# A change to a kernel

A Trainium2 kernel in raw Bass. Each change is traced through the code before it is run; then its result is given, and at the end why.

## The inputs

From the reference program:

~~~python
D_MODEL = 1024
BATCH = 1
SEQ = 256
DEPTH = 2
N_A_LAYERS = DEPTH // 2
N_B_LAYERS = DEPTH - N_A_LAYERS
D_RNN = D_MODEL
LRU_BLOCKS = 4
LRU_BLOCK_W = D_RNN // LRU_BLOCKS
CONV_W = 4
LRU_C = 8.0
N_HEADS = 8
HEAD_DIM = D_MODEL // N_HEADS
ROT_DIM = HEAD_DIM // 4
ROPE_THETA = 500000.0
MOBA_BLOCK = 256
MOBA_TOPK = 3
Q_CHUNK = 64
N_EXPERTS = 64
N_GROUPS = 8
TOPK_GROUPS = 4
TOPK_EXPERTS = 8
D_EXPERT = 256
D_SHARED = 256
ROUTED_SCALE = 2.5
MOE_ROW_BLOCK = 256
PLE_DIM = 256
DN_ALPHA = (2 * DEPTH) ** 0.25
DN_BETA = (8 * DEPTH) ** -0.25
LN_EPS = 1e-5
kernel_name = 'yoco_rglru_moba_moe_deepnorm'
~~~

The reference program's inputs, by name, type and shape:

~~~text
x: float32 [1, 256, 1024]
p: float32 [2, 1, 256, 256]
ln_g: float32 [2, 2, 1024]
ln_b: float32 [2, 2, 1024]
a_w_in: float32 [1, 1024, 2048]
a_b_in: float32 [1, 2048]
a_conv_w: float32 [1, 4, 1024]
a_conv_b: float32 [1, 1024]
a_gate_a_w: float32 [1, 4, 256, 256]
a_gate_a_b: float32 [1, 4, 256]
a_gate_i_w: float32 [1, 4, 256, 256]
a_gate_i_b: float32 [1, 4, 256]
a_lambda: float32 [1, 1024]
a_w_out: float32 [1, 1024, 1024]
kv_ln_g: float32 [1024]
kv_ln_b: float32 [1024]
w_kv: float32 [1024, 2048]
b_w_q: float32 [1, 1024, 1024]
b_w_o: float32 [1, 1024, 1024]
router_w: float32 [2, 1024, 64]
router_b: float32 [2, 64]
exp_w_gate: float32 [2, 64, 1024, 256]
exp_w_up: float32 [2, 64, 1024, 256]
exp_w_down: float32 [2, 64, 256, 1024]
sh_w_gate: float32 [2, 1024, 256]
sh_w_up: float32 [2, 1024, 256]
sh_w_down: float32 [2, 256, 1024]
ple_w: float32 [2, 256, 1024]
ple_gate_w: float32 [2, 1024, 1024]
~~~

## The kernel

This version passes the check below. Parts that the changes do not touch are left out, as marked.

~~~python
from contextlib import ExitStack
import numpy as np
import concourse.bass as bass
from concourse import mybir
F32 = mybir.dt.float32
F32R = mybir.dt.float32r
BF16 = mybir.dt.bfloat16
I32 = mybir.dt.int32
ALU = mybir.AluOpType
ACT = mybir.ActivationFunctionType
AX_X = mybir.AxisListType.X
P = 128
D = 1024
KC = D // P
T = 256
TC = T // P
HALF = 512
NH, DH = 8, 128
# ... lines 19 to 22 left out
DE = 256
# ... lines 24 to 26 left out
LAYERS = 2
ALPHA = float((2 * LAYERS) ** 0.25)
LN_EPS = 1e-5
KV_NORM = 2
# ... lines 31 to 33 left out
NJ = T // CAP
OVER = 32
NCOL = NJ * NE + 1
NOBLK = NJ * NE
# ... lines 38 to 46 left out
IN_GROUP = [g for g in range(GROUPS) for _ in range(SIZES[g])]
# ... lines 48 to 61 left out
def rest_counts():
    counts, table = [0] * 4, {}
    for q in range(0, NE, 2):
        if q >= TAIL or IN_GROUP[q] in HALVED:
# ... lines 66 to 78 stand in the diff
TABLE = 4 + OVER + 8
NITER_MIN = 1
NITER_MAX = 1 + OVER // 4
AWAY = 1000.0
UNIT = 2048
NUNITS = 18
# ... lines 85 to 99 left out
def build(nc, xt_d, x_d, pt_d, cst_d, cstb_d, chan_d, rows_d, tab_d, win_d, gates_d, wout_d, shared_d,
          router_d, experts_d, ple_d, pgate_d, wkv_d, wq_d, wo_d, out_d):
    ctx = ExitStack()
    with ctx:
# ... lines 104 to 108 left out
        z = sb("z", [P, TC, D])
        lnp = sb("lnp", [P, 2, D])
        R = sb("scratch", [P, 3, KC, T])
        z_at, lnp_at, scratch_at = (base + i * TC * D * 4 for i in range(3))
        def split(name, shape, offset):
            return nc.alloc_sbuf_tensor_at(name, shape, F32R, offset=offset)
        x_res = sb("x_res", [P, TC, D])
        R2 = sb("scratch2", [P, R2_SIZE])
        xres_at, scratch2_at = base + 3 * TC * D * 4 + KC * T * 4 * 2, base + 4 * TC * D * 4 + KC * T * 4 * 2
        W = sb("weights", [P, NUNITS, UNIT])
        xT = sb("xT", [P, KC, T])
# ... lines 120 to 126 left out
        mv = sb("mv", [P, TC, 2])
        lnv = sb("lnv", [P, TC, 4])
# ... lines 129 to 137 left out
        flat = R[:, :, :, :].rearrange("p a k t -> p (a k t)")
        at = [0]
# ... lines 140 to 155 left out
        ohT = cut_split("onehot_T", [P, T])
        y_hi = split("y_hi", [P, D], xres_at)
        y_lo = split("y_lo", [P, D], xres_at + D * 4)
        wslot = sb("slot_weight", [P, 1])
        routw = flat[:, 4 * D:5 * D].rearrange("p (k e) -> p k e", k=KC)
        rt = flat[:, 5 * D:6 * D].rearrange("p (a c e) -> p a c e", a=8, c=TC)
        shT = flat[:, 4 * D + 2 * P:4 * D + 2 * P + TC * DE].rearrange("p (f c s) -> p f c s", f=FC, c=TC)
# ... lines 163 to 181 left out
        mwT = flat[:, 4 * D:4 * D + 2 * P]
# ... lines 183 to 185 left out
        oT = xT
        tokm = z
        ropet = R2[:, 12 * P:12 * P + 8 * ROT].rearrange("p (a h d) -> p a h d", a=2, h=4)
        prob = R2[:, 0:6 * P].rearrange("p (b n) -> p b n", b=2)
        prT = z[:, :, :].rearrange("p c n -> p (c n)")[:, 0:4 * 3 * P].rearrange("p (b n) -> p b n", b=4)
# ... lines 191 to 196 stand in the diff
        iota = cst[:, C_IOTA:C_IOTA + CAP]
        small = sem("small_loaded")
        x_in = sem("x_loaded")
# ... lines 200 to 203 left out
        out_s = sem("out_stored")
        names = {}
        def S(name):
            if name not in names:
                names[name] = sem(name)
            return names[name]
        loaded_at, loads_of = {}, [0] * NUNITS
        def planned(name, u):
            loads_of[u] += 16
            loaded_at[name] = (u, loads_of[u])
            return u
        def E(s):
            if s == 5:
                return flat
            u = 15 if s == 6 else 3 * s
            return W[:, u:u + 3, :].rearrange("p a n -> p (a n)")
        loaded_at["win0"] = (0, 0)
# ... lines 221 to 227 left out
        def planned_after(L):
            planned(f"ple_{L}", 3)
            for i in range(4):
                planned(f"pg{i}_{L}", 4 + i)
            planned(f"ln2_{L}", 11)
        def planned_shared(L):
            for i in range(3):
                planned(f"sh{i}_{L}", 3 * SHARED_SLOT + i)
# ... lines 236 to 239 left out
        for name, u in (("wk3", 12), ("wq0", 13), ("wq1", 14), ("wq2", 0), ("wq3", 1), ("wv0", 2), ("wv1", 15), ("wv2", 16),
                        ("wv3", 17)):
# ... lines 242 to 246 left out
        def unit(name):
            return W[:, loaded_at[name][0], :]
        def kmajor(name):
            return unit(name).rearrange("p (k n) -> p k n", k=2)
        def arrived(eng, name):
            u, n = loaded_at[name]
            eng.wait_ge(unit_sem[u], n)
# ... lines 254 to 259 stand in the diff
                sums_at[stage, what] = len(sums_at) + 1
# ... lines 261 to 267 stand in the diff
            return W[:, u, :].rearrange("p (k n) -> p k n", k=4)
        def half(h):
            return slice(h * HALF, h * HALF + HALF)
        def own(c):
            return slice(c * P, c * P + P)
# ... lines 273 to 278 left out
        def _(sp):
            def load(name, src):
                sp.dma_start(unit(name), src).then_inc(unit_sem[loaded_at[name][0]], 16)
            def gate_up(L, p, src):
                sp.dma_start(E(SLOT_OF[p])[:, 0:GU], src[:, 0:GU]).then_inc(S(f"gu{p // 2 % 4}_loaded_{L}"), 16)
            def gate_up_part(L, p, src, part, k0, k1):
                ks = slice(k0 * 2 * DE, k1 * 2 * DE)
                sp.dma_start(E(SLOT_OF[p])[:, ks], src[:, ks]).then_inc(S(f"{GATE_UP[part]}{p // 2 % 4}_loaded_{L}"), 16)
            def down(L, p, src):
                sp.dma_start(E(SLOT_OF[p])[:, GU:EXPERT], src[:, GU:EXPERT]).then_inc(S(f"down{p // 2 % 4}_loaded_{L}"), 16)
# ... lines 289 to 298 left out
            sp.dma_start(xT[:, 4:6, :], xt_d[:, 4:6, :]).then_inc(S("xT2_loaded"), 16)
            first_weights(2)
            for i in range(1, 4):
                load(f"win{i}", win_d[i])
# ... lines 303 to 310 left out
            sp.dma_start(x_res[:, :, :], x_d).then_inc(x_in, 16)
# ... lines 312 to 317 left out
            sp.wait_ge(S("sums"), sums_at["mix0", "t2"])
            sp.wait_ge(S("mix_mm"), 2)
            expert(0, 0)
            def expert_loop(L):
# ... lines 322 to 375 left out
                load(f"ple_{L}", ple_d[L])
                load(f"ln2_{L}", rows_d[(4 * L + 2) * D:(4 * L + 4) * D].rearrange("(a l) -> a l", a=1).broadcast_to([P, 2 * D]))
                for i in range(4):
                    load(f"pg{i}_{L}", pgate_d[L, i])
# ... lines 380 to 382 left out
            for i in range(3):
                load(f"sh{i}_0", shared_d[0, i])
# ... lines 385 to 387 left out
            for i in range(3):
                load(f"wk{i}", wkv_d[0, i])
            last = sp.value_load(tab[0:1, 0, 0, TABLE - 2:TABLE - 1], min_val=NITER_MIN - 1, max_val=NITER_MAX - 1)
            sp.wait_ge(S("down_mm_0"), last * 4 + (2 * GROUPS + 2))
            load("wk3", wkv_d[0, 3])
            load("wq0", wq_d[0])
            load("wq1", wq_d[1])
            load("wq2", wq_d[2])
# ... lines 396 to 405 stand in the diff
            sp.wait_ge(S("x2_out"), TC * 2)
            expert(1, 2)
            sp.wait_ge(S("q_mm"), TC * 2)
            for i in range(3):
                load(f"sh{i}_1", shared_d[1, i])
# ... lines 411 to 413 left out
            sp.wait_ge(S("value_mm"), NH)
            gate_up(1, 4, experts_d[1, 4])
            sp.wait_ge(S("mix_mm"), 2 * MIX)
# ... lines 417 to 428 stand in the diff
            def mm(out, lhsT, rhs, first, last, shared_bank=False):
                return nc.tensor.matmul(out, lhsT, rhs, start=first, stop=last, skip_group_check=shared_bank)
            def bank(b, n=HALF):
                return PS[:, b, 0:n]
            pe.wait_ge(S("pads0"), 1)
            for _ in range(5):
                mm(bank(0, T), z[:, 0, 0:P], z[:, 0, 0:T], True, True)
            for b in range(KC):
                if b == 1:
                    pe.wait_ge(S("win0_2_loaded"), 16)
                elif b and b % 2 == 0:
                    arrived(pe, f"win{b // 2}")
# ... lines 441 to 443 left out
                for k in range(KC):
                    if b == 0 and k % 2 == 0:
                        pe.wait_ge(S(f"xT{k // 2}_loaded"), 16)
                    if b == 0 and k % 4 == 0:
                        pe.wait_ge(S(f"win0_{k // 4}_loaded"), 16)
                    m = mm(bank(4 + b % 4, T), w[:, b % 2, k, :], xT[:, k, :], k == 0, k == KC - 1)
                m.then_inc(S("xb_mm"), 1)
            def gates(b):
                if b == 0:
                    arrived(pe, "gates0")
                    arrived(pe, "gates1")
# ... lines 455 to 458 left out
                for g in range(2):
                    w = unit(f"gates{g}").rearrange("p (n c d) -> p n c d", n=4, c=2)
                    for cc in range(2):
                        m = mm(PS[:, b % 4, g * T:g * T + T], w[:, n, cc, dc * P:dc * P + P],
                               xc[:, 2 * n + cc, :], cc == 0, cc == 1)
                m.then_inc(S("gate_mm"), 1)
            def y_block(b):
                if b % 2 == 0:
                    arrived(pe, f"win{4 + b // 2}")
# ... lines 468 to 472 left out
                for k in range(KC):
                    m = mm(bank(4 + b % 4, T), w[:, b % 2, k, :], xT[:, k, :], k == 0, k == KC - 1)
# ... lines 475 to 480 left out
            def product(L, b, lhs, weight):
                for k in range(4):
                    m = mm(bank(b), lhs[:, k, :], weight[:, k, :], k == 0, k == 3)
                m.then_inc(S("mix_mm"), 1)
            def mix(L):
                A, C, B, E = (mix_bank(L, c, h) for c in range(TC) for h in range(2))
                for i in range(4):
                    arrived(pe, f"{('wout', 'wo')[L]}{i}")
                pe.wait_ge(*(S("hy"), 4) if L == 0 else (S("oT_out"), 2))
                product(L, A, mix_lhs(L, 0, 0), mix_weight(L, 0, 0))
                pe.wait_ge(S("sums"), sums_at[f"mix{L}", "t1"])
                pe.wait_ge(S("sums"), sums_at[f"mix{L}", "s1"])
                product(L, C, SUM[0], weight_sum(L, 0))
                pe.wait_ge(S("sums"), sums_at[f"mix{L}", "t2"])
                pe.wait_ge(S("sums"), sums_at[f"mix{L}", "s2"])
                product(L, B, SUM[1], weight_sum(L, 1))
                pe.wait_ge(S("first_out"), L + 1)
                for k in range(4):
                    m = mm(bank(A), mix_lhs(L, 0, 1)[:, k, :], mix_weight(L, 1, 0)[:, k, :], False, k == 3, True)
                m.then_inc(S("mix_mm"), 1)
                pe.wait_ge(S("sums"), sums_at[f"mix{L}", "e"])
                for k in range(4):
                    m = mm(bank(C), SUM[3][:, k, :], mix_weight(L, 1, 1)[:, k, :], False, k == 3, True)
                m.then_inc(S("mix_mm"), 1)
                pe.wait_ge(S("sums"), sums_at[f"mix{L}", "t3"])
                product(L, E, SUM[2], mix_weight(L, 0, 1))
            def last_mix(L, i):
                if i == 0:
                    pe.wait_ge(S("sums"), sums_at[f"mix{L}", "t4"])
                for k in range(4):
                    m = mm(bank(6 + i, T), mix_lhs(L, 1, 1)[:, k, :], mix_weight(L, 0, 0)[:, k, i * T:i * T + T],
                           k == 0, k == 3)
                m.then_inc(S(("mix_front", "mix_mm")[i]), 1)
            def turn(src, c, b, done, ready=None, count=0):
                for j in range(2):
                    if ready:
                        pe.wait_ge(S(ready), count + j)
                    for k in range(4):
                        m = nc.tensor.transpose(PS[:, b + j, k * P:k * P + P],
                                                src[:, c, (4 * j + k) * P:(4 * j + k + 1) * P], ident)
                    m.then_inc(S(done), 1)
            def ple(L, c, h):
                for k in range(2):
                    m = mm(bank(4 + 2 * c + h), ptk[:, k, own(c)], kmajor(f"ple_{L}")[:, k, half(h)], k == 0, k == 1)
                return m
            def moe(L):
                def router(c):
                    pe.wait_ge(S("xT_out"), 12 * L + 2 * c + 2)
                    for k in range(KC):
                        m = mm(PS[:, 4 + 2 * c, 0:NE], xT[:, k, own(c)], routw[:, k, L * NE:L * NE + NE], k == 0, k == KC - 1)
                    m.then_inc(S("logit_mm"), 1)
                def residual(c, h):
                    mm(bank(2 * c + h), cst[:, C_AI:C_AI + P], x_res[:, c, half(h)], True, False, True)
# ... lines 534 to 572 left out
                def last_scatter(c, h):
                    mm(bank(2 * c + h), ohT[:, own(c)], y_hi[:, half(h)], False, False, True)
                    mm(bank(2 * c + h), ohT[:, own(c)], y_lo[:, half(h)], False, True, True).then_inc(S(f"summed_{L}"), 1)
# ... lines 576 to 608 left out
                def expert_group(g, it, b, slots, loads, first=False, own_gather=False, next_gather=False,
# ... lines 610 to 683 left out
                    for h in range(2):
                        for f in range(FC):
                            for s, slot in enumerate(slots):
                                r = s * rows
                                m = mm(PS[r:r + rows, 4 + h, :], hT[:, f, r:r + rows],
                                       E(slot)[:, GU + f * D + h * HALF:GU + f * D + h * HALF + HALF],
                                       f == 0, f == FC - 1, True)
                        m.then_inc(S(f"down_mm_{L}"), 1)
                    if first:
# ... lines 693 to 713 left out
                arrived(pe, f"ple_{L}")
                pe.wait_ge(S("ple_in"), 16 * L + 16)
                ple(L, 1, 0)
                pe.wait_ge(S(f"y_out_{L}"), n * 4 + 2 * GROUPS)
# ... lines 718 to 748 stand in the diff
                for k in ks:
                    m = mm(bank(b), lhs[:, k, own(c)], kmajor(f"{name}{k // 2}")[:, k % 2, half(h)], k == 0, k == KC - 1)
                if KC - 1 in ks:
                    m.then_inc(S(done), 1)
            def heads(c, b, count):
                pe.wait_ge(S("rope"), count)
                turn(tokm, c, b, "heads_mm")
            for i in range(4):
                arrived(pe, f"wk{i}")
# ... lines 758 to 764 stand in the diff
            pe.wait_ge(S("xT_out"), 8 + 4)
            pe.wait_ge(S("hT_out"), 2 * KC)
            project(hkT, "wk", 1, 0, 2, "k_mm")
            heads(0, 0, 2)
            project(hkT, "wk", 1, 1, 3, "k_mm")
            for i in range(4):
                arrived(pe, f"wq{i}")
            project(xT, "wq", 0, 0, 4, "q_mm")
            heads(1, 2, 4)
            project(xT, "wq", 0, 1, 5, "q_mm")
            project(xT, "wq", 1, 0, 6, "q_mm")
            heads(0, 4, 6)
            project(xT, "wq", 1, 1, 7, "q_mm")
            def values_in(h, c, ks):
                project(hkT, "wv", c, h, 2 * h + c, "v_mm", ks)
            def head_scores(h):
# ... lines 781 to 783 left out
                mm(PS[:, b, 0:P], qT[:, h, 0:P], kT[:, h, 0:P], True, False, True)
                mm(PS[:, b, 0:P], ident_b, causal_b, False, True, True)
                mm(PS[:, b, P:3 * P], qT[:, h, P:T], kT[:, h, :], True, False, True)
                mm(PS[:, b, 2 * P:3 * P], ident_b, causal_b, False, True, True).then_inc(S("score_mm"), 1)
# ... lines 788 to 795 left out
            def head_values(h):
                b, o = (h // 2) % 2, (h % 2) * T
# ... lines 798 to 847 left out
        def _(act):
            def a(out, in_, f, **kw):
                return nc.scalar.activation(out, in_, f, **kw)
            for j in (0, 1, 3):
                act.dma_start(xT[:, 2 * j:2 * j + 2, :], xt_d[:, 2 * j:2 * j + 2, :]).then_inc(S(f"xT{j}_loaded"), 16)
            act.dma_start(chan[:, :], chan_d).then_inc(S("chan_loaded"), 16)
            def load_norm(n):
                act.dma_start(lnp[:, :, :], rows_d[2 * n * D:2 * (n + 1) * D].rearrange("(a l e) -> a l e", a=1, l=2)
                              .broadcast_to([P, 2, D])).then_inc(S("norm_loaded"), 16)
# ... lines 857 to 867 left out
            act.dma_start(rb[:, :, :], rows_d[8 * D:8 * D + LAYERS * NE].rearrange("(a l e) -> a l e", a=1, l=LAYERS)
                          .broadcast_to([P, LAYERS, NE])).then_inc(small, 16)
# ... lines 870 to 889 left out
            def deviation(q, c):
                act.wait_ge(S("norm_var"), TC * q + c + 1)
                a(lnv[:, c, 0:1], mv[:, c, 1:2], ACT.Sqrt, bias=eps[:, 0:1]).then_inc(S("norm_sd"), 1)
            def copy_xT(n, c, b):
                for j in range(2):
                    act.wait_ge(S("xT_mm"), 4 * n + 2 * c + j + 1)
                    a(xT[:, 4 * j:4 * j + 4, own(c)], PS[:, b + j, :].rearrange("p (k s) -> p k s", k=4), ACT.Copy
                      ).then_inc(S("xT_out"), 1)
            def first_product(L):
                act.wait_ge(S("mix_mm"), MIX * L + 1)
                a(joint, PS[:, mix_bank(L, 0, 0), :], ACT.Copy).then_inc(S("first_out"), 1)
            def moe(L):
                def rounded(c):
# ... lines 903 to 905 left out
                    a(x_hi[:, c, :], x_res[:, c, :], ACT.Copy).then_inc(S("x_hi"), 1)
                def scores(c):
                    act.wait_ge(S("logit_mm"), 2 * L + c + 1)
                    a(score[:, c, :], PS[:, 4 + 2 * c, 0:NE], ACT.Sigmoid).then_inc(S("scored"), 1)
# ... lines 910 to 919 left out
                def gathered(q, bank_no):
                    a(xg[:, 2 * q:2 * q + 2, :].rearrange("p k s -> p (k s)"), PS[:, bank_no, :], ACT.Copy
                      ).then_inc(S(f"gathered_{L}"), 1)
                for q, b in enumerate((6, 5, 7, 4)):
# ... lines 924 to 926 left out
                a(mwT, PS[:, 4, 0:2 * P], ACT.Copy).then_inc(S("rank_t_out"), 1)
                def expert_group(g, it, b, first=False, own_gather=False, next_gather=False):
# ... lines 929 to 933 left out
                    if not first:
# ... lines 935 to 941 left out
                    for h in range(2):
                        act.wait_ge(S(f"down_mm_{L}"), g * 2 + h + 1)
                        a(y_hi[:, half(h)], PS[:, 4 + h, :], ACT.Copy, scale=wslot[:, 0:1]
# ... lines 945 to 948 left out
                        act.wait_ge(S("table"), 1 * L + 1)
                        act.dma_start(ptk[:, :, :], pt_d[:, L]).then_inc(S("ple_in"), 16)
                n = act.value_load(tab[0:1, L, 0, TABLE - 1:TABLE], min_val=NITER_MIN, max_val=NITER_MAX)
# ... lines 952 to 972 stand in the diff
                      scale=chan[:, V_KG + k:V_KG + k + 1], bias=chan[:, V_KB + k:V_KB + k + 1]).then_inc(S("hT_out"), 1)
            def tokens_out(n, mm_done, done, c, h, b):
                act.wait_ge(S(mm_done), n)
                a(tokm[:, c, half(h)], PS[:, b, :], ACT.Copy).then_inc(S(done), 1)
            def heads_out(n, dst, c, b, done):
                act.wait_ge(S("heads_mm"), n)
                a(dst[:, 0:4, own(c)], PS[:, b, :].rearrange("p (k s) -> p k s", k=4), ACT.Copy).then_inc(S(done), 1)
            def values_out(n, h, c):
# ... lines 981 to 989 stand in the diff
            tokens_out(2, "k_mm", "copied", 0, 1, 1)
            tokens_out(3, "k_mm", "copied", 1, 0, 2)
# ... lines 992 to 1009 left out
            def turned(h):
# ... lines 1011 to 1013 left out
                a(prT[:, h % 4, :], PS[:, 6 + h % 2, 0:3 * P], ACT.Copy).then_inc(S("probT_out"), 1)
            def heads_done(j):
                act.wait_ge(S("value_mm"), 2 * j + 2)
                a(oT[:, 2 * j:2 * j + 2, :].rearrange("p k t -> p (k t)"), PS[:, j % 2, :], ACT.Copy
# ... lines 1018 to 1038 left out
            act.dma_start(routw, router_d).then_inc(S("router_loaded"), 16)
            turned(7)
            for j in range(1, 4):
# ... lines 1042 to 1049 stand in the diff
            nc.gpsimd.memset(pads[:, :, 0:3], 0.0).then_inc(S("pads0"), 1)
            nc.gpsimd.memset(eps[:, :], LN_EPS).then_inc(S("pads0"), 1)
            nc.gpsimd.memset(onesr[:, :], 1.0).then_inc(S("pads0"), 1)
# ... lines 1053 to 1056 left out
        def _(dve):
            count = [0]
            def step(ins):
                link(dve, chain, count, ins)
# ... lines 1061 to 1064 left out
            step(v.tensor_scalar(lam[:, 2, :], lam[:, 1, :], 2.0, None, ALU.add))
            step(v.reciprocal(lam[:, 2, :], lam[:, 2, :]))
            step(v.tensor_tensor(lam[:, 2, :], lam[:, 2, :], lam[:, 1, :], ALU.mult))
            step(v.tensor_tensor(lam[:, 3, :], lam[:, 2, :], lam[:, 2, :], ALU.mult))
            step(v.tensor_scalar(lam[:, 4, :], lam[:, 3, :], 1.0 / 17, 1.0 / 15, ALU.mult, ALU.add))
            for m in (13, 11, 9, 7, 5, 3, 1):
                step(v.tensor_tensor(lam[:, 4, :], lam[:, 4, :], lam[:, 3, :], ALU.mult))
                step(v.tensor_scalar(lam[:, 4, :], lam[:, 4, :], 1.0 / m, None, ALU.add))
            step(v.scalar_tensor_tensor(lam[:, 4, :], lam[:, 4, :], 2.0, lam[:, 2, :], ALU.mult, ALU.mult))
            step(v.tensor_scalar(lam[:, 3, :], chan[:, V_LAM:V_LAM + KC], -1.0, 0.0, ALU.mult, ALU.max))
            step(v.tensor_tensor(lam[:, 4, :], lam[:, 4, :], lam[:, 3, :], ALU.add))
            v.tensor_scalar(lam[:, 5, :], lam[:, 4, :], LRU_C / 2, None, ALU.mult).then_inc(S("lam_ready"), 1)
            for b in range(KC):
                dve.wait_ge(S("xb_out"), b + 1)
                x4 = pads[:, b % 4, :]
                step(v.tensor_scalar(xc[:, b, :], x4[:, 0:T], chan[:, V_CW + b:V_CW + b + 1],
                                     chan[:, V_CB + b:V_CB + b + 1], ALU.mult, ALU.add))
                for k in range(1, 4):
                    w = chan[:, V_CW + 8 * k + b:V_CW + 8 * k + b + 1]
                    ins = v.scalar_tensor_tensor(xc[:, b, :], x4[:, k:k + T], w, xc[:, b, :], ALU.mult, ALU.add)
# ... lines 1085 to 1088 left out
            def weight_sums(L):
                b12 = mix_weight(L, 0, 1)
# ... lines 1091 to 1093 left out
                v.tensor_tensor(weight_sum(L, 0), b12, mix_weight(L, 0, 0), ALU.subtract).then_inc(S("sums"), 1)
                for i in range(2, 4):
                    arrived(dve, f"{('wout', 'wo')[L]}{i}")
                dve.wait_ge(S("sums"), sums_at[f"mix{L}", "t1"])
                v.tensor_tensor(weight_sum(L, 1), mix_weight(L, 1, 1), weight_sum(L, 0), ALU.subtract).then_inc(S("sums"), 1)
            def last_weight_sum(L):
                dve.wait_ge(S("mix_mm"), MIX * L + 1)
                dve.wait_ge(S("sums"), sums_at[f"mix{L}", "t2"])
                v.tensor_tensor(mix_weight(L, 0, 0), mix_weight(L, 1, 0), weight_sum(L, 1), ALU.subtract
                                ).then_inc(S("sums"), 1)
# ... lines 1104 to 1128 left out
            def half_stats(c, h, src):
                v.bn_stats(stats[:, c, h, :], src[:, c, half(h)]).then_inc(chain, 1)
                count[0] += 1
            def variance(q, c, n=2):
                dve.wait_ge(chain, count[0])
                v.bn_aggr(mv[:, c, :], stats[:, c, 0:n, :].rearrange("p a b -> p (a b)")).then_inc(S("norm_var"), 1)
                dve.wait_ge(S("norm_var"), TC * q + c + 1)
            def norm(q, c, out, src, z, gains, free=None, n=2):
# ... lines 1137 to 1140 left out
                dve.wait_ge(S("norm_sd"), TC * q + c + 1)
                step(v.reciprocal(lnv[:, c, 1:2], lnv[:, c, 0:1]))
                if free:
                    dve.wait_ge(*free)
                for h in range(2):
                    v.scalar_tensor_tensor(x_res[:, c, half(h)], z[:, c, half(h)], lnv[:, c, 1:2],
                                           gains[:, D + h * HALF:D + h * HALF + HALF], ALU.mult, ALU.add
                                           ).then_inc(S(out), 1)
            def quarter_stats(i, z):
                v.bn_stats(stats[:, 1, i, :], z[:, 1, i * T:i * T + T]).then_inc(chain, 1)
                count[0] += 1
            def added(out, a, b):
                return v.tensor_tensor(out, a, b, ALU.add)
            def scaled(z, c, h, b):
                return v.scalar_tensor_tensor(z[:, c, half(h)], x_res[:, c, half(h)], ALPHA, b, ALU.mult, ALU.add)
            def operand_sums(L):
                a11, a21, a12 = mix_lhs(L, 0, 0), mix_lhs(L, 1, 0), mix_lhs(L, 0, 1)
# ... lines 1158 to 1161 left out
                added(SUM[0], a21, mix_lhs(L, 1, 1)).then_inc(S("sums"), 1)
                dve.wait_ge(S("sums"), sums_at[f"mix{L}", "s1"])
                v.tensor_tensor(SUM[1], SUM[0], a11, ALU.subtract).then_inc(S("sums"), 1)
                dve.wait_ge(S("sums"), sums_at[f"mix{L}", "s2"])
                v.tensor_tensor(SUM[3], a12, SUM[1], ALU.subtract).then_inc(S("sums"), 1)
                v.tensor_tensor(SUM[2], a11, a21, ALU.subtract).then_inc(S("sums"), 1)
                b12 = mix_weight(L, 0, 1)
                v.tensor_tensor(b12, mix_weight(L, 1, 1), b12, ALU.subtract).then_inc(S("sums"), 1)
            def moe(L):
                z_in = (mixed, z)[L]
                A, C, B, E = (PS[:, mix_bank(L, c, h), :] for c in range(TC) for h in range(2))
                operand_sums(L)
                dve.wait_ge(S("mix_mm"), MIX * L + 2)
                scaled(z_in, 1, 1, C).then_inc(S("sums"), 1)
                last_weight_sum(L)
                dve.wait_ge(S("mix_mm"), MIX * L + 3)
                dve.wait_ge(S("first_out"), L + 1)
                step(added(joint, joint, B))
                step(scaled(z_in, 0, 1, joint))
                step(scaled(z_in, 1, 0, joint))
                dve.wait_ge(S("sums"), sums_at[f"mix{L}", "e"])
                step(added(z_in[:, 1, half(1)], z_in[:, 1, half(1)], joint))
                dve.wait_ge(S("mix_mm"), MIX * L + 4)
                step(scaled(z_in, 0, 0, A))
                half_stats(0, 0, z_in)
                dve.wait_ge(S("mix_mm"), MIX * L + 5)
                step(added(z_in[:, 0, half(1)], z_in[:, 0, half(1)], C))
                half_stats(0, 1, z_in)
# ... lines 1190 to 1193 left out
                step(added(z_in[:, 1, half(1)], z_in[:, 1, half(1)], E))
                step(added(z_in[:, 1, half(0)], z_in[:, 1, half(0)], E))
                quarter_stats(2, z_in)
                quarter_stats(3, z_in)
                for i in range(2):
                    cols = slice(i * T, i * T + T)
                    dve.wait_ge(*((S("mix_front"), L + 1), (S("mix_mm"), MIX * L + MIX))[i])
                    step(added(z_in[:, 1, cols], z_in[:, 1, cols], PS[:, 6 + i, 0:T]))
                    quarter_stats(i, z_in)
                norm(3 * L, 1, "x1_out", z_in[:, 1, :], z_in, gains, n=4)
                def route(c):
                    dve.wait_ge(S("scored"), 2 * L + c + 1)
                    step(v.tensor_tensor(choice[:, c, :], score[:, c, :], rb[:, L, :], ALU.add))
# ... lines 1207 to 1210 left out
                    step(v.tensor_tensor(gs, m8[:, c, :, 0], m8[:, c, :, 1], ALU.add))
# ... lines 1212 to 1248 left out
                v.scalar_tensor_tensor(krow, PS[:, 4, TC * NE:TC * NE + NE], float(NE), cst[:, C_KEY:C_KEY + NE],
                                       ALU.mult, ALU.add).then_inc(S("ranks_read"), 1)
# ... lines 1251 to 1263 left out
                v.tensor_scalar(place, cst[:, C_MAP:C_MAP + 2 * NE], cst[:, C_CM + 2:C_CM + 3], sortv[:, 1:2],
                                ALU.subtract, ALU.is_equal).then_inc(S("placed"), 1)
                def sorted_tables():
# ... lines 1267 to 1272 left out
                    v.tensor_scalar(order[0:1, L, :], PS[0:1, 7, 2 * P + NE:3 * P], 0.0, None, ALU.add).then_inc(S("ordered"), 1)
# ... lines 1274 to 1358 left out
                def column(row, at, top):
                    return dve.value_load(tab[0:1, L, row, bass.ds(at, 1)], min_val=0, max_val=top)
                with dve.Fori(0, n) as i:
                    for b in range(2):
                        def hots():
                            cols = [column(0, i * 4 + (4 + s), NOBLK) for s in range(4)]
                            for s in range(4):
                                for c in range(TC):
                                    ins = v.tensor_scalar(oh[:, c, s * CAP:s * CAP + CAP], iota,
                                                          rankt[:, c, bass.ds(cols[s], 1)], None, ALU.is_equal)
                            return ins
                        def weighted():
                            cols = [column(0, i * 4 + (2 * b + s), NOBLK) for s in range(2)]
                            ps = [column(1, i * 4 + (2 * b + s), NE - 1) for s in range(2)]
                            for s in range(2):
                                for c in range(TC):
                                    ins = v.tensor_scalar(ohw[:, c, s * CAP:s * CAP + CAP], iota,
                                                          rankt[:, c, bass.ds(cols[s], 1)],
                                                          wgtt[:, c, bass.ds(ps[s], 1)], ALU.is_equal, ALU.mult)
                            return ins
# ... lines 1379 to 1390 stand in the diff
                        if (c, h) == (1, 1):
                            continue
                        dve.wait_ge(S(f"summed_{L}"), 2 * h + c + 1)
                        v.bn_stats(stats[:, c, h, :], PS[:, 2 * c + h, :]).then_inc(chain, 1)
                        count[0] += 1
                for c in range(TC):
                    if c:
                        dve.wait_ge(S(f"summed_{L}"), 4)
                        v.bn_stats(stats[:, 1, 1, :], PS[:, 3, :]).then_inc(chain, 1)
                        count[0] += 1
# ... lines 1401 to 1422 stand in the diff
            after(0, n)
            def rope(t, c, h, b):
                src = PS[:, b, :].rearrange("p (h d) -> p h d", d=DH)
                dst = tokm[:, c, half(h)].rearrange("p (h d) -> p h d", d=DH)
# ... lines 1427 to 1433 left out
                v.tensor_tensor(ropet[:, 0], src[:, :, 0:ROT], cc, ALU.mult)
                v.tensor_tensor(ropet[:, 1, :, 0:HR], src[:, :, HR:ROT], s_neg, ALU.mult)
                step(v.tensor_tensor(ropet[:, 1, :, HR:ROT], src[:, :, 0:HR], s_pos, ALU.mult))
                v.tensor_tensor(dst[:, :, 0:ROT], ropet[:, 0], ropet[:, 1], ALU.add).then_inc(S("rope"), 1)
            def heads_out(n, dst, c, b, done):
                dve.wait_ge(S("heads_mm"), n)
                v.tensor_copy(dst[:, 4:8, own(c)], PS[:, b, :].rearrange("p (k s) -> p k s", k=4)).then_inc(S(done), 1)
# ... lines 1441 to 1453 left out
            def probs(h):
                dve.wait_ge(S("exped"), h + 1)
                step(v.reciprocal(mxs[:, h, :, 3], mxs[:, h, :, 2]))
# ... lines 1457 to 1469 left out
def constants():
# ... lines 1471 to 1493 left out
    own = p[:, None] // NE == np.arange(2 * NE)[None, :] // NE
# ... lines 1495 to 1569 left out
~~~

## The check

Each version is built for the chip and then run in the instruction-level simulator with its race detector on. The run must end, and the outputs must be finite and agree with the reference within bounds. A version can fail by a data race, a semaphore race, a deadlock, NaN or inf, wrong values, a read of memory that it has not written, or a refusal by the build. The simulator fills memory that was never written with NaN and refuses most reads of bytes that still belong to an earlier tile.

## Change 1, to the kernel above

~~~diff
--- before.py
+++ after.py
@@ -66,13 +66,13 @@
             counts[q // 2 % 4] += 64 if q == RESIDENT else 32
             table[q // 2] = counts[q // 2 % 4]
     return table
-PIECES = {(L, c, h): [(2 * c + h, 0, HALF)] for L in range(LAYERS) for c in range(TC) for h in range(2)}
-PIECES[1, 1, 1] = [(3, 0, HALF // 2), (0, HALF // 2, HALF // 2)]
 GATE_UP = ("gu", "gu_rest")
 SHARED_SLOT = 4
 SLOT_OF, FREED_BY = ring()
-SEVEN = ("mix0", "mix1")
-SUM_ORDER = {"mix": ("t1", "t2", "s1", "s2", "s4", "s3", "t3", "e", "t4")}
+SEVEN = ("mix0", "pg0", "mix1", "pg1")
+SUM_ORDER = {"mix": ("t1", "t2", "s1", "s2", "s4", "s3", "t3", "e", "t4"),
+             "pg": ("t1", "t2", "s1", "s2", "s4", "s3", "t3", "t4")}
+FIRST_OUT = {"mix0": 1, "pg0": 2, "mix1": 4, "pg1": 5}
 assert FREED_BY[RESIDENT:RESIDENT + 2] == [0, 0]
 REST = rest_counts()
 assert sorted(SLOT_OF[TAIL:TAIL + 2]) == [0, 4] and sorted(SLOT_OF[TAIL + 2:]) == [5, 6]
@@ -191,6 +191,8 @@
         mxs = wgtt[:, 0, :].rearrange("p (h c a) -> p h c a", h=NH, c=TC)
         SUM = [R2[:, i * HALF:i * HALF + HALF].rearrange("p (k s) -> p k s", k=4) for i in range(2)]
         SUM += [flat[:, 5 * D + i * HALF:5 * D + i * HALF + HALF].rearrange("p (k s) -> p k s", k=4) for i in range(2)]
+        GSUM = SUM[:2] + [flat[:, 2 * D + i * HALF:2 * D + i * HALF + HALF].rearrange("p (k s) -> p k s", k=4)
+                          for i in range(2)]
         joint = R2[:, 2 * HALF:3 * HALF]
         PS = ctx.enter_context(nc.psum_tensor("ps", [P, 8, HALF], F32))
         ident = cst[:, C_ID:C_ID + P]
@@ -254,6 +256,8 @@
         def mix_bank(L, c, h):
             return (2 * c + h) ^ (2 * L)
         MIX = 7
+        GATE = 8
+        OUT_PIECES = ((0, 0, HALF), (0, HALF, HALF), (1, HALF, HALF), (1, 0, T), (1, T, T))
         sums_at = {}
         for stage in SEVEN:
             for what in SUM_ORDER[stage[:-1]]:
@@ -261,7 +265,17 @@
         def mix_lhs(L, c, j):
             return (yv, oT)[L][:, 4 * j:4 * j + 4, own(c)]
         def mix_weight(L, j, h):
-            u = loaded_at[("wout0", "wo0")[L]][0] + 2 * j
+            return block_of(("wout0", "wo0")[L], j, h)
+        def gate_weight(L, j, h):
+            return block_of(f"pg0_{L}", j, h)
+        def gate_lhs(c, j):
+            return xT[:, 4 * j:4 * j + 4, own(c)]
+        GATE_BANK = {"A": 0, "B": 2, "C": 1, "D": 3}
+        GATE_LAST = (2, 0)
+        def gate_sum(i):
+            return W[:, 15 + i, :].rearrange("p (k n) -> p k n", k=4)
+        def block_of(name, j, h):
+            u = loaded_at[name][0] + 2 * j
             return W[:, u:u + 2, :].rearrange("p u (k n) -> p (u k) n", k=2)[:, :, half(h)]
         def weight_sum(L, i):
             u = ((3, 14), (7, 8))[L][i]
@@ -396,10 +410,13 @@
             load("wq3", wq_d[3])
             load("wv0", wkv_d[1, 0])
             sp.wait_ge(S("down_mm_0"), n * 4 + 2 * GROUPS)
-            for i in range(1, 4):
+            load("wv3", wkv_d[1, 3])
+            sp.wait_ge(S("ple_mm"), 1)
+            sp.wait_ge(S("pgate_mm"), 4)
+            sp.wait_ge(S("sums"), sums_at["pg0", "t4"])
+            for i in range(1, 3):
                 load(f"wv{i}", wkv_d[1, i])
-            sp.wait_ge(S("ple_mm"), 1)
-            sp.wait_ge(S("pgate_mm"), TC * 2)
+            sp.wait_ge(S("pgate_mm"), GATE)
             for i in range(4):
                 load(f"wo{i}", wo_d[i])
             sp.wait_ge(S("k_mm"), TC * 2)
@@ -417,12 +434,9 @@
             expert(1, 0)
             expert(1, 1)
             expert_loop(1)
-            for c in range(TC):
-                for h in range(2):
-                    for j, (b, i, w) in enumerate(PIECES[1, c, h]):
-                        sp.wait_ge(S("x_out"), 4 + 2 * c + h + 1 + j)
-                        sp.dma_start(out_d[0, P * c:P * c + P, HALF * h + i:HALF * h + i + w],
-                                     x_res[:, c, HALF * h + i:HALF * h + i + w]).then_inc(out_s, 16)
+            for n, (c, at, w) in enumerate(OUT_PIECES):
+                sp.wait_ge(S("x_out"), len(OUT_PIECES) + n + 1)
+                sp.dma_start(out_d[0, P * c:P * c + P, at:at + w], x_res[:, c, at:at + w]).then_inc(out_s, 16)
             sp.wait_ge(out_s, 16 * (TC * 2 + 1))
         @block.tensor
         def _(pe):
@@ -718,31 +732,51 @@
                 for c in range(TC):
                     last_scatter(c, 1)
             def after(L):
-                def pgate(c, h):
-                    for b, i, n in PIECES[L, c, h]:
-                        if b != 2 * c + h:
-                            pe.wait_ge(S("pgate"), 4 * L + b + 1)
-                        for k in range(KC):
-                            if (c, h) == (0, 0) and k % 2 == 0:
-                                arrived(pe, f"pg{k // 2}_{L}")
-                            m = mm(bank(b, n), xT[:, k, own(c)],
-                                   kmajor(f"pg{k // 2}_{L}")[:, k % 2, h * HALF + i:h * HALF + i + n], k == 0, k == KC - 1)
-                        m.then_inc(S("pgate_mm"), 1)
+                stage = f"pg{L}"
+                bank_of = GATE_BANK
+                def product(b, lhs, weight, first=True):
+                    for k in range(4):
+                        m = mm(bank(bank_of[b]), lhs[:, k, :], weight[:, k, :], first and k == 0, k == 3, not first)
+                    m.then_inc(S("pgate_mm"), 1)
+                def last_product(i):
+                    if i == 0:
+                        pe.wait_ge(S("sums"), sums_at[stage, "t4"])
+                    else:
+                        pe.wait_ge(S("pgate"), 5 * L + 1)
+                    for k in range(4):
+                        m = mm(bank(GATE_LAST[i], T), gate_lhs(1, 1)[:, k, :], gate_weight(L, 0, 0)[:, k, i * T:i * T + T],
+                               k == 0, k == 3)
+                    m.then_inc(S("pgate_mm"), 1)
                 ple(L, 0, 0)
                 ple(L, 0, 1)
                 turn(x_res, 0, 0, "xT_mm", "x2_out", 4 * L + 1)
                 ple(L, 1, 1).then_inc(S("ple_mm"), 1)
                 pe.wait_ge(S("xT_out"), 12 * L + 4 + 2)
-                pgate(0, 0)
+                arrived(pe, f"pg0_{L}")
+                arrived(pe, f"pg1_{L}")
+                product("A", gate_lhs(0, 0), gate_weight(L, 0, 0))
                 turn(x_res, 1, 2, "xT_mm", "x2_out", 4 * L + 3)
-                pgate(0, 1)
+                arrived(pe, f"pg2_{L}")
+                arrived(pe, f"pg3_{L}")
+                pe.wait_ge(S("first_out"), FIRST_OUT[stage])
+                product("A", gate_lhs(0, 1), gate_weight(L, 1, 0), False)
+                pe.wait_ge(S("sums"), sums_at[stage, "s1"])
+                product("C", GSUM[0], gate_sum(0))
                 pe.wait_ge(S("xT_out"), 12 * L + 4 + 4)
-                pgate(1, 0)
+                pe.wait_ge(S("sums"), sums_at[stage, "s2"])
+                product("B", GSUM[1], gate_sum(1))
+                pe.wait_ge(S("first_out"), FIRST_OUT[stage] + 1)
+                pe.wait_ge(S("sums"), sums_at[stage, "s4"])
+                product("C", GSUM[3], gate_weight(L, 1, 1), False)
+                pe.wait_ge(S("sums"), sums_at[stage, "t3"])
+                product("D", GSUM[2], gate_weight(L, 0, 1))
                 if L == 0:
                     turn(x_res, 0, 0, "xT_mm", "x_out", 1)
+                last_product(0)
+                if L == 0:
                     pe.wait_ge(S("norm_z"), 1)
                     turn(z, 0, 4, "hT_mm")
-                pgate(1, 1)
+                last_product(1)
             moe(0)
             after(0)
             def project(lhs, name, c, h, b, done, ks=range(KC)):
@@ -758,7 +792,8 @@
             pe.wait_ge(S("xT_out"), 8 + 2)
             pe.wait_ge(S("hT_out"), KC)
             project(hkT, "wk", 0, 0, 0, "k_mm")
-            turn(x_res, 1, 2, "xT_mm", "x_out", 3)
+            pe.wait_ge(S("x_out"), len(OUT_PIECES))
+            turn(x_res, 1, 2, "xT_mm")
             pe.wait_ge(S("norm_z"), 2)
             turn(z, 1, 6, "hT_mm")
             project(hkT, "wk", 0, 1, 1, "k_mm")
@@ -952,21 +987,34 @@
                 with act.Fori(0, n) as i:
                     for b in range(2):
                         expert_group(i * 2 + (GROUPS + b), i + ITERS, b, own_gather=b == 0)
-            def gate(L, c, h):
-                for j, (b, i, n) in enumerate(PIECES[L, c, h]):
-                    act.wait_ge(S("pgate_mm"), 4 * L + 2 * c + h + 1 + j)
-                    a(z[:, c, h * HALF + i:h * HALF + i + n], PS[:, b, 0:n], ACT.Sigmoid).then_inc(S("pgate"), 1)
+            def first_gate_product(L):
+                act.wait_ge(S("pgate_mm"), GATE * L + 1)
+                a(joint, PS[:, GATE_BANK["A"], :], ACT.Copy).then_inc(S("first_out"), 1)
+            def fifth_gate_product(L):
+                act.wait_ge(S("pgate_mm"), GATE * L + 3)
+                a(z[:, 1, half(1)], PS[:, GATE_BANK["C"], :], ACT.Copy).then_inc(S("first_out"), 1)
+            def gate(L, n):
+                c, at, w = OUT_PIECES[n]
+                if n == 0:
+                    act.wait_ge(S("pgate_mm"), GATE * L + 2)
+                    src = PS[:, GATE_BANK["A"], :]
+                else:
+                    act.wait_ge(S("gate_sum"), 4 * L + n)
+                    src = z[:, c, at:at + w]
+                a(z[:, c, at:at + w], src, ACT.Sigmoid).then_inc(S("pgate"), 1)
             def after(L):
                 deviation(3 * L + 1, 0)
                 copy_xT(3 * L + 1, 0, 0)
                 deviation(3 * L + 1, 1)
-                gate(L, 0, 0)
+                first_gate_product(L)
                 copy_xT(3 * L + 1, 1, 2)
-                gate(L, 0, 1)
+                gate(L, 0)
+                fifth_gate_product(L)
+                gate(L, 1)
             moe(0)
             after(0)
-            def kv_gain(c, b):
-                for k in range(KC):
+            def kv_gain(c, b, ks=range(KC)):
+                for k in ks:
                     if k % 4 == 0:
                         act.wait_ge(S("hT_mm"), 2 * c + k // 4 + 1)
                     a(hkT[:, k, own(c)], PS[:, b + k // 4, (k % 4) * P:(k % 4 + 1) * P], ACT.Identity,
@@ -981,9 +1029,11 @@
                 act.wait_ge(S("v_mm"), n)
                 a(vt[:, c, half(h)], PS[:, 2 * h + c, :], ACT.Copy).then_inc(S("v_out"), 1)
             deviation(KV_NORM, 0)
-            gate(0, 1, 0)
-            kv_gain(0, 4)
-            gate(0, 1, 1)
+            gate(0, 2)
+            kv_gain(0, 4, range(0, 4))
+            gate(0, 3)
+            gate(0, 4)
+            kv_gain(0, 4, range(4, 8))
             deviation(KV_NORM, 1)
             tokens_out(1, "k_mm", "copied", 0, 0, 0)
             kv_gain(1, 6)
@@ -1042,8 +1092,8 @@
                 heads_done(j)
             moe(1)
             after(1)
-            gate(1, 1, 0)
-            gate(1, 1, 1)
+            for n in range(2, 5):
+                gate(1, n)
         @block.gpsimd
         def _(pool):
             nc.gpsimd.memset(z[:, 0, 0:T], 0.0).then_inc(S("pads0"), 1)
@@ -1379,12 +1429,71 @@
                         expert_group(i * 2 + (GROUPS + b), i + ITERS, False, hots if b == 0 else None, weighted,
                                      hots_mid=True)
                 return n
-            def gated(L, c, h):
-                for j, (b, i, n) in enumerate(PIECES[L, c, h]):
-                    cols = slice(h * HALF + i, h * HALF + i + n)
-                    dve.wait_ge(S("pgate"), 4 * L + 2 * c + h + 1 + j)
-                    step(v.tensor_tensor(z[:, c, cols], z[:, c, cols], PS[:, 4 + 2 * c + h, i:i + n], ALU.mult))
-                    v.tensor_tensor(x_res[:, c, cols], x_res[:, c, cols], z[:, c, cols], ALU.add).then_inc(S("x_out"), 1)
+            def gated(L, n):
+                c, at, w = OUT_PIECES[n]
+                cols = slice(at, at + w)
+                dve.wait_ge(S("pgate"), 5 * L + n + 1)
+                step(v.tensor_tensor(z[:, c, cols], z[:, c, cols], PS[:, 4 + 2 * c + at // HALF, at % HALF:at % HALF + w], ALU.mult))
+                v.tensor_tensor(x_res[:, c, cols], x_res[:, c, cols], z[:, c, cols], ALU.add).then_inc(S("x_out"), 1)
+            def gate_sums(L):
+                stage = f"pg{L}"
+                a11, a21, a12, a22 = gate_lhs(0, 0), gate_lhs(1, 0), gate_lhs(0, 1), gate_lhs(1, 1)
+                b12 = gate_weight(L, 0, 1)
+                arrived(dve, f"pg0_{L}")
+                arrived(dve, f"pg1_{L}")
+                v.tensor_tensor(gate_sum(0), b12, gate_weight(L, 0, 0), ALU.subtract).then_inc(S("sums"), 1)
+                arrived(dve, f"pg2_{L}")
+                arrived(dve, f"pg3_{L}")
+                dve.wait_ge(S("sums"), sums_at[stage, "t1"])
+                v.tensor_tensor(gate_sum(1), gate_weight(L, 1, 1), gate_sum(0), ALU.subtract).then_inc(S("sums"), 1)
+                dve.wait_ge(S("xT_out"), 12 * L + 4 + 4)
+                added(GSUM[0], a21, a22).then_inc(S("sums"), 1)
+                dve.wait_ge(S("sums"), sums_at[stage, "s1"])
+                v.tensor_tensor(GSUM[1], GSUM[0], a11, ALU.subtract).then_inc(S("sums"), 1)
+                dve.wait_ge(S("sums"), sums_at[stage, "s2"])
+                v.tensor_tensor(GSUM[3], a12, GSUM[1], ALU.subtract).then_inc(S("sums"), 1)
+                v.tensor_tensor(GSUM[2], a11, a21, ALU.subtract).then_inc(S("sums"), 1)
+                v.tensor_tensor(b12, gate_weight(L, 1, 1), b12, ALU.subtract).then_inc(S("sums"), 1)
+            def last_gate_sum(L):
+                dve.wait_ge(S("pgate_mm"), GATE * L + 1)
+                v.tensor_tensor(gate_weight(L, 0, 0), gate_weight(L, 1, 0), gate_sum(1), ALU.subtract).then_inc(S("sums"), 1)
+            def joined(L):
+                dve.wait_ge(S("pgate_mm"), GATE * L + 4)
+                dve.wait_ge(S("first_out"), FIRST_OUT[f"pg{L}"] + 1)
+                step(added(joint, joint, PS[:, GATE_BANK["B"], :]))
+                step(added(z[:, 1, half(1)], z[:, 1, half(1)], joint))
+                dve.wait_ge(S("pgate_mm"), GATE * L + 5)
+                added(z[:, 0, half(1)], joint, PS[:, GATE_BANK["C"], :]).then_inc(S("gate_sum"), 1)
+            def joined_last(L):
+                dve.wait_ge(S("pgate_mm"), GATE * L + 6)
+                added(z[:, 1, half(1)], z[:, 1, half(1)], PS[:, GATE_BANK["D"], :]).then_inc(S("gate_sum"), 1)
+                step(added(z[:, 1, half(0)], joint, PS[:, GATE_BANK["D"], :]))
+                for i in range(2):
+                    cols = slice(i * T, i * T + T)
+                    dve.wait_ge(S("pgate_mm"), GATE * L + 7 + i)
+                    added(z[:, 1, cols], z[:, 1, cols], PS[:, GATE_LAST[i], 0:T]).then_inc(S("gate_sum"), 1)
+                    if i == 0:
+                        gated(L, 2)
+                        if L == 0:
+                            dve.wait_ge(S("x_out"), 3)
+                            quarter_stats(2, x_res)
+                            quarter_stats(3, x_res)
+                for n in (3, 4):
+                    gated(L, n)
+                    if L == 0:
+                        dve.wait_ge(S("x_out"), n + 1)
+                        quarter_stats(n - 3, x_res)
+            def kv_norm(c, n):
+                variance(KV_NORM, c, n)
+                dve.wait_ge(S("norm_sd"), TC * KV_NORM + c + 1)
+                step(v.reciprocal(lnv[:, c, 1:2], lnv[:, c, 0:1]))
+                v.tensor_scalar(z[:, c, :], x_res[:, c, :], mv[:, c, 0:1], lnv[:, c, 1:2], ALU.subtract, ALU.mult
+                                ).then_inc(S("norm_z"), 1)
+            def turned_x(c):
+                for j in range(2):
+                    dve.wait_ge(S("xT_mm"), 8 + 2 * c + j + 1)
+                    v.tensor_copy(xT[:, 4 * j:4 * j + 4, own(c)],
+                                  PS[:, 2 * c + j, :].rearrange("p (k s) -> p k s", k=4)).then_inc(S("xT_out"), 1)
             def after(L, n):
                 for h in range(2):
                     for c in range(TC):
@@ -1401,22 +1510,23 @@
                     arrived(dve, f"ln2_{L}")
                     norm(3 * L + 1, c, "x2_out", PS[:, 2 * c:2 * c + 2, :].rearrange("p a n -> p (a n)"), z,
                          unit(f"ln2_{L}"), (S(f"summed_{L}"), 4))
-                for c in range(TC):
-                    for h in range(2):
-                        gated(L, c, h)
-                        if L == 0:
-                            dve.wait_ge(S("x_out"), 2 * c + h + 1)
-                            half_stats(c, h, x_res)
-                    if L == 0:
-                        variance(KV_NORM, c)
-                        dve.wait_ge(S("norm_sd"), TC * KV_NORM + c + 1)
-                        step(v.reciprocal(lnv[:, c, 1:2], lnv[:, c, 0:1]))
-                        v.tensor_scalar(z[:, c, :], x_res[:, c, :], mv[:, c, 0:1], lnv[:, c, 1:2], ALU.subtract, ALU.mult
-                                        ).then_inc(S("norm_z"), 1)
-                        for j in range(2):
-                            dve.wait_ge(S("xT_mm"), 8 + 2 * c + j + 1)
-                            v.tensor_copy(xT[:, 4 * j:4 * j + 4, own(c)],
-                                          PS[:, 2 * c + j, :].rearrange("p (k s) -> p k s", k=4)).then_inc(S("xT_out"), 1)
+                gate_sums(L)
+                gated(L, 0)
+                if L == 0:
+                    dve.wait_ge(S("x_out"), 1)
+                    half_stats(0, 0, x_res)
+                last_gate_sum(L)
+                joined(L)
+                gated(L, 1)
+                if L == 0:
+                    dve.wait_ge(S("x_out"), 2)
+                    half_stats(0, 1, x_res)
+                    kv_norm(0, 2)
+                    turned_x(0)
+                joined_last(L)
+                if L == 0:
+                    kv_norm(1, 4)
+                    turned_x(1)
             dve.wait_ge(small, 16 * 4)
             dve.wait_ge(x_in, 16)
             n = moe(0)
~~~

### Trace

1. The hunks in order.
   - Hunk 1 drops `PIECES`. `SEVEN` becomes mix0, pg0, mix1, pg1, with a `pg` order of eight sums and `FIRST_OUT` = 1, 2, 4, 5.
   - Hunk 2 adds `GSUM`: the first two of `SUM`, plus two slices at `flat` 2D.
   - Hunks 3 and 4 add `GATE = 8`, `OUT_PIECES`, `GATE_BANK` A0 B2 C1 D3, `GATE_LAST` (2, 0), `gate_sum` in units 15 and 16, and `block_of`.
   - Hunk 5 reorders the wv and wo loads. Hunk 6 stores five output pieces.
   - Hunk 7 replaces the PE gate matmuls with seven block products. Hunk 8 adds an `x_out` wait before the second turn.
   - Hunks 9 to 11 change the ACT gates, `kv_gain` and the tail.
   - Hunks 12 and 13 change the DVE sums, joins, norms and turns.

2. Algebra. A is split by token block c and K half j; B by K half j and column half h.
   - t1 = B12-B11, t2 = B22-t1, s1 = A21+A22, s2 = s1-A11, s4 = A12-s2, s3 = A11-A21, t3 = B22-B12, t4 = B21-t2.
   - Bank A holds A11·B11, then adds A12·B21, which is C11.
   - C holds s1·t1, later plus s4·B22. B holds s2·t2. D holds s3·t3. The last product is A22·t4.
   - `joined` forms joint = P1+P6, then z[1, half 1] = P5+joint, then z[0, half 1] = joint + (P5+P3) = C12.
   - `joined_last` adds D, giving C22, and forms joint+D+A22·t4, which is C21. The identities hold.

3. Counts.
   - `pgate_mm` per layer: A is 1, A again 2, C 3, B 4, C again 5, D 6, last 7 and 8. ACT waits for 1, 2 and 3; DVE for 1, 4, 5, 6, 7 and 8. These agree.
   - `gate_sum` gets one increment in `joined` and three in `joined_last`, so `4 * L + n` for n = 1..4 fits.
   - `pgate` and `x_out` get five a layer. `sp.wait_ge(S("x_out"), len(OUT_PIECES) + n + 1)` runs 6..10, and five stores meet `16 * (TC * 2 + 1)` = 80.
   - `sums` is emitted t1, t2, s1, s2, s4, s3, t3, t4, which matches `SUM_ORDER["pg"]`.

4. Can layer 0 deadlock?
   - DVE `gate_sums` waits for `xT_out` 8. ACT supplies it after `first_gate_product`, which needs only `pgate_mm` 1.
   - PE then gets `first_out` 2, s1, s2, `first_out` 3, s4 and t3.
   - PE's `turn(x_res, 0, 0, "xT_mm", "x_out", 1)` needs `x_out` 1 and 2. `gated(0)` and `gated(1)` give those, and need nothing later than `pgate_mm` 5.
   - `last_product(0)` needs t4, already issued. `norm_z` 1 comes from `kv_norm(0, 2)`, whose `norm_sd` ACT supplies in `deviation(KV_NORM, 0)`.
   - `turned_x(0)` needs `xT_mm` 10, already issued by PE. No cycle appears.

5. Bank 2 in layer 0. `GATE_LAST[0]` = 2 is also bank B. Can `last_product(0)` overwrite it before DVE reads it in `step(added(joint, joint, PS[:, GATE_BANK["B"], :]))`? The turn just before waits for `x_out` 2, and `gated(0, 1)` stands after `joined` on DVE, with its operand depending on ACT's gate after `gate_sum`. That `x_out` wait closes the layer 0 case.

6. Bank 0 in layer 0. `GATE_LAST[1]` = 0, and the turn for x_res token block 0 writes banks 0 and 1.
   - DVE reads them in `turned_x(0)`: `PS[:, 2 * c + j, :]`, so bank 0 for j = 0.
   - PE's order is turn into 0 and 1, `last_product(0)`, `pe.wait_ge(S("norm_z"), 1)`, `turn(z, 0, 4, "hT_mm")`, `last_product(1)`.
   - Before writing bank 0, `last_product(1)` waits only `pe.wait_ge(S("pgate"), 5 * L + 1)`, which is `pgate` 1, met long before by `gate(0, 0)`.
   - DVE's order is `kv_norm(0, 2)`, which increments `norm_z`, and then `turned_x(0)`. So `norm_z` 1 comes before the copy out of bank 0, not after it.
   - `turn(z, 0, 4, ...)` carries no `ready`, so it waits for nothing more.
   - The copy increments `xT_out`, but PE waits for no such value (9 or more) until `pe.wait_ge(S("xT_out"), 8 + 2)`, printed after `after(0)`.
   - Nothing orders the DVE read of bank 0 with the PE write into it. The PSUM page of the Trainium skill says a TensorE write and a VectorE read of one bank and quadrant at once is a collision. The old code put its last piece there with a wait on `pgate` only in layer 1; layer 0 used bank 3.

7. Bank 2 in layer 1. The turn is under `if L == 0`, so the `x_out` wait of step 5 is gone.
   - `last_product(0)` waits only for t4. DVE issues t4 in `last_gate_sum(1)`, before `joined(1)` reads bank 2.
   - PE has waited for `first_out` 6, s4 and t3, none of which follow `joined`. The matmul with `start` true into bank 2 and the DVE read of P6 are unordered.

8. The `first_out` count in the mix.
   - `FIRST_OUT` lists `"mix1": 4`, but the mix still says `pe.wait_ge(S("first_out"), L + 1)`, and `moe` on DVE says `dve.wait_ge(S("first_out"), L + 1)`. No hunk touches either.
   - Values: mix0 brings 1; pg0 brings 2 and 3. In layer 1 the waits ask for 2 and pass at 3.
   - PE may add A12·B21 into bank A of the mix while ACT's `first_product(1)` still copies it to `joint`, and DVE may read `joint` before that copy. The waits on t1, s1, t2 and s2 come from DVE and say nothing of this copy by ACT.

9. Remaining places.
   - wv1 and wv2 land in units 15 and 16, where `gate_sum` lives. SP waits `pgate_mm` 4, past both PE reads, and t4, which is past DVE's last read of `gate_sum(1)`. That closes.
   - `last_gate_sum` overwrites B11 after `pgate_mm` 1, after its reader.
   - `added` with one PSUM input and one SBUF input is legal on VectorE; fp32 writes of z are ordinary.

10. Weighing. The algebra, counts and loads hold, and no cycle is seen. Three pairs of accesses lack an order: bank 0 in layer 0 (step 6), then the mix of layer 1 (step 8), then bank 2 in layer 1 (step 7). Each is fixed by the code, so a race detector should meet one on any schedule, the layer 0 bank 0 pair first. Wrong values could follow, but would come after. The forecast is a data race.

Verdict before the run: it fails with a data race (chance of passing: 3 in 100).

### Result

The version failed with a data race.

~~~text
PsumBankConflict: PSUM bank conflict (core 0): PE WRITE(ps) and the earlier DVE READ(ps) both use PSUM bank 0, partitions 0-31, and nothing orders them: the earlier instruction is DVE instruction #563 and engine PE is only synchronized with DVE instructions through #562.
Prior Instruction I-10336 : DVE TensorCopy wait:S[xT_mm]>=9 out=[dt.float32@xT_set:[[2048, 128], [256, 4], [1, 128]]] in=[dt.float32@ps_set:[[4096, 128], [1, 512]]]  update:S[xT_out]++1
Current Instruction I-5464 :  PE Matmult wait:S[pgate]>=1 out=[dt.float32@ps_set:[[4096, 128], [1, 256]]] in=[dt.float32@weights_set+8448:[[36864, 128], [1, 256]], dt.float32@xT_set+1152:[[2048, 128], [1, 128]]] start_tensor_calc=True stop_tensor_calc=False tile_size=(128, 128) tile_position=(0, 0) 
~~~

## Trying a fix

Step 6 found this: I-5464 is `last_product(1)` writing bank 0 on `pgate` 1; I-10336, DVE #563, is the copy in `turned_x(0)` raising `xT_out` to 9. PE needs that 9. The unordered pairs of steps 7 and 8 need `gate_sum` and `FIRST_OUT` waits.

~~~diff
--- before.py
+++ after.py
@@ -509,5 +509,5 @@
                 pe.wait_ge(S("sums"), sums_at[f"mix{L}", "s2"])
                 product(L, B, SUM[1], weight_sum(L, 1))
-                pe.wait_ge(S("first_out"), L + 1)
+                pe.wait_ge(S("first_out"), FIRST_OUT[f"mix{L}"])
                 for k in range(4):
                     m = mm(bank(A), mix_lhs(L, 0, 1)[:, k, :], mix_weight(L, 1, 0)[:, k, :], False, k == 3, True)
@@ -742,6 +742,9 @@
                     if i == 0:
                         pe.wait_ge(S("sums"), sums_at[stage, "t4"])
+                        pe.wait_ge(S("gate_sum"), 4 * L + 1)
                     else:
                         pe.wait_ge(S("pgate"), 5 * L + 1)
+                        if L == 0:
+                            pe.wait_ge(S("xT_out"), 8 + 1)
                     for k in range(4):
                         m = mm(bank(GATE_LAST[i], T), gate_lhs(1, 1)[:, k, :], gate_weight(L, 0, 0)[:, k, i * T:i * T + T],
@@ -1226,5 +1229,5 @@
                 last_weight_sum(L)
                 dve.wait_ge(S("mix_mm"), MIX * L + 3)
-                dve.wait_ge(S("first_out"), L + 1)
+                dve.wait_ge(S("first_out"), FIRST_OUT[f"mix{L}"])
                 step(added(joint, joint, B))
                 step(scaled(z_in, 0, 1, joint))
~~~

`xT_out` 9 follows the bank 0 read and needs only `xT_mm` 9, which PE has already issued. `gate_sum` 1 or 5 follows the bank 2 read and needs at most the fifth gate product, ahead of the wait. The mix of layer 1 waits for its own `first_out` 4. No cycle or miscount appears. The remaining risk is a hidden clash, likely over `flat`, `joint` or a weight unit used by left-out lines. Chance of passing: 77 in 100.

The patched version passed the check.

The pass bears out the four edited waits together; no hunk ran alone, and the patched version was not run on a chip. The patch cures the fault and keeps the seven products. In layer 0 it gives up any overlap of the last piece with the first `turned_x(0)` copy. The forecast's "needs only `xT_mm` 9" holds beyond what PE has already waited for: `kv_norm(0, 2)` stands earlier on DVE and waits for `norm_sd`, but PE's wait for `norm_z` 1 already follows it. Its remark on left-out lines was a stated guess.

## Why change 1 failed

The deciding rule is in the message and in the Trainium skill's PSUM page: a TensorE write and a VectorE read of one bank and quadrant at once collide, and reads return wrong data. If the two overlap, the run could end with error status 1004 and wrong values (not run). Before the change, the last piece of layer 0 used bank 3, and the mixes alone raised `first_out` in the printed lines, so `L + 1` was its count.

The trace in hindsight. The forecast was right. Step 6 decided it. Step 5's layer 0 closing holds, since `x_out` 2 follows `joined` on DVE.

Steps 7 and 8 named three more missing orders, and recounting confirms them. Step 8 holds two, since both PE's add into bank A and DVE's read of `joint` lack an order with ACT's copy. So step 10's "three pairs" is one short, and its "counts" do not all hold, because the mix's `first_out` waits are miscounted. In layer 1 bank 2 waited only for t4, with no `x_out` turn. In the mix, `first_out` is already 3 when `L + 1` asks for 2. The patched version closes all three: it adds `gate_sum` `4 * L + 1` and uses `FIRST_OUT[f"mix{L}"]`, which is 4 in layer 1. The message shows only the bank 0 pair, and no run tested the other three alone. Nothing decisive rested on left-out lines.

To carry over. When a change gives a PSUM bank a new writer, check for each layer that the write is ordered, directly or through other waits, after the last access by another engine to the same bank and quadrant; an increment by the instruction just before that access is not enough; when a shared counter gains increments, recount every old wait on it.
